# A change to a kernel

A Trainium2 kernel in raw Bass. Each change is traced through the code before it is run; then its result is given, and at the end why.

## The inputs

From the reference program:

~~~python
D_MODEL = 1024
BATCH = 1
SEQ = 2048
DEPTH = 2
GRID_W = 64
CTX_LEN = 256
N_MIXERS = 2
N_A = (DEPTH + 1) // 2
N_B = DEPTH // 2
N_HEADS = 8
NOPE_DIM = 128
ROPE_DIM = 64
V_DIM = 128
Q_LORA = 384
KV_LORA = 256
ATTN_W = N_HEADS * V_DIM
MLA_IN = Q_LORA + KV_LORA + ROPE_DIM + ATTN_W
ROPE_BASE = 10000.0
Q_BLOCK = 128
CONV_W = D_MODEL
CONV_K = 31
CONV_PAD = CONV_K // 2
EPS = 1e-6
kernel_name = "hybrid_mla_conformer_prefix_dit"
_drawn_inputs = setup_inputs
def setup_inputs(seed: int = 0) -> dict:
    key = jax.random.key(seed)
    ks = iter(jax.random.split(key, 32))
    f32 = jnp.float32
    def nrm(shape, scale):
        return jax.random.normal(next(ks), shape, f32) * scale
    d = D_MODEL
    return {
        "x": nrm((BATCH, SEQ, d), 1.0),
        "c": nrm((BATCH, d), 1.0),
        "ctx": nrm((BATCH, CTX_LEN, d), 1.0),
        "c_ctx": nrm((d,), 1.0),
        "w_mod": nrm((DEPTH, d, 3 * d), 0.3 * d ** -0.5),
        "b_mod": nrm((DEPTH, 3 * d), 0.01),
        "g_pre": 1.0 + nrm((DEPTH, d), 0.02),
        "g_post": 1.0 + nrm((DEPTH, d), 0.02),
        "mla_w_in": nrm((N_A, d, MLA_IN), d ** -0.5),
        "mla_g_q": 1.0 + nrm((N_A, Q_LORA), 0.02),
        "mla_w_uq": nrm((N_A, Q_LORA, N_HEADS * (NOPE_DIM + ROPE_DIM)), Q_LORA ** -0.5),
        "mla_g_kv": 1.0 + nrm((N_A, KV_LORA), 0.02),
        "mla_w_ukv": nrm((N_A, KV_LORA, N_HEADS * (NOPE_DIM + V_DIM)), KV_LORA ** -0.5),
        "mla_w_o": nrm((N_A, ATTN_W, d), ATTN_W ** -0.5),
        "cv_w_in": nrm((N_B, d, 3 * CONV_W), d ** -0.5),
        "cv_w_dw": nrm((N_B, CONV_K, 1, CONV_W), CONV_K ** -0.5),
        "cv_b_dw": nrm((N_B, CONV_W), 0.01),
        "cv_g_ln": 1.0 + nrm((N_B, CONV_W), 0.02),
        "cv_b_ln": nrm((N_B, CONV_W), 0.01),
        "cv_w_o": nrm((N_B, CONV_W, d), CONV_W ** -0.5),
    }
def setup_inputs(seed=0):
    import zlib
    import numpy as np
    out = dict(_drawn_inputs(seed))
    spreads = {}
    factors = {'ctx': 5.01,
     'c_ctx': 3.106,
     'b_mod': 3.262,
     'g_pre': 8.0,
     'g_post': 8.0,
     'mla_g_q': 8.0,
     'mla_g_kv': 8.0,
     'cv_b_dw': 46.778,
     'cv_g_ln': 35.909,
     'cv_b_ln': 64.0}
    for name, (base, spread) in spreads.items():
        noise = np.random.default_rng([zlib.crc32(name.encode()), seed]).standard_normal(out[name].shape)
        drawn = base * np.exp(spread * noise) if base else spread * noise
        out[name] = __import__('jax').numpy.asarray(drawn.astype(out[name].dtype))
    for name, factor in factors.items():
        out[name] = (out[name] * factor).astype(out[name].dtype)
    return out
~~~

## The kernel

This version passes the check below. Parts that the changes do not touch are left out, as marked.

~~~python
import itertools
from contextlib import ExitStack
import numpy as np
import concourse.bass as bass
from concourse import mybir
F32 = mybir.dt.float32
F32R = mybir.dt.float32r
ALU = mybir.AluOpType
ACT = mybir.ActivationFunctionType
AXX = mybir.AxisListType.X
P = 128
D = 1024
KD = D // P
SEQ, CTX = 2048, 256
TOK = SEQ + CTX
BLK = 512
NBLK = SEQ // BLK
HEADS, NOPE, ROPE, VDIM = 8, 128, 64, 128
QL, KVL = 384, 256
KQ, KKV = QL // P, KVL // P
CONV_K, PAD = 31, 15
PHASES = 8
CCH = P // PHASES
NCOL = SEQ // PHASES
# ... lines 25 to 28 left out
NKT = TOK // P
NCHUNK = 5
MOD_TILES = 2 * 3 * KD
MOD_FIRST = 2 * KD
MOD_LATER = MOD_TILES - MOD_FIRST
SLOTS = NKT + 1
# ... lines 35 to 43 left out
class Net:
# ... lines 45 to 48 left out
    def sems(self, name, n):
        return [self.sem(f"{name}{i}") for i in range(n)]
# ... lines 51 to 61 stand in the diff
        if at:
            st.enter_context(nc.sbuf_tensor("to_" + name, [P, at // 4], F32))
        return st.enter_context(nc.sbuf_tensor(name, shape, dtype))
def load_first(nc, net, sp, pieces):
    for x in pieces:
        if x < 2 * NCHUNK:
            dst, src, sem = ((net.kr_raw, net.kr, net.s_krin), (net.k_raw, net.kn[0], net.s_k1))[x // NCHUNK]
# ... lines 69 to 118 left out
    return nc.scalar.activation(out, sums, ACT.Sqrt, scale=1.0 / n, bias=net.eps[:])
def split3(nc, out, whi, wlo, xhi, xlo, first, last):
    nc.tensor.matmul(out, whi, xhi, start=first, stop=False)
    nc.tensor.matmul(out, whi, xlo, start=False, stop=False)
    return nc.tensor.matmul(out, wlo, xhi, start=False, stop=last)
# ... lines 124 to 137 left out
def front(nc, net):
    R = BLK // P
# ... lines 140 to 146 left out
    def outputs(t, name):
        kind, i = name[0], int(name[1])
        end = t == LAST
        if kind in "RG":
# ... lines 151 to 170 left out
    with nc.cleanup_on_exit(), ExitStack() as st:
# ... lines 172 to 174 left out
        wst = sb("w", [P, 2, D])
        whi, wlo = sb("whi", [P, 3, D], F32R), sb("wlo", [P, 3, D], F32R)
# ... lines 177 to 182 left out
        hhi, hlo = (h0hi, h1hi), (h0lo, h1lo)
        raw = lat[:, 0:6 * BLK].rearrange("p (m n) -> p m n", m=6)
# ... lines 185 to 199 left out
        ps = st.enter_context(nc.psum_tensor("fr_ps", [P, 4, BLK], F32))
        T = st.enter_context(nc.psum_tensor("fr_T", [P, 2, BLK], F32))
# ... lines 202 to 212 left out
        block = st.enter_context(nc.Block())
# ... lines 214 to 243 left out
            def load_w(g):
                name = seq[g][1]
                c = CHUNKS.index(name if name[0] != "C" else "R" + name[1])
                n = width_of(name)
                sp.dma_start(w_slot(g)[:, 0:n], net.w_front[c, :, 0:n]).then_inc(s_w[g % 3], 16)
# ... lines 249 to 414 left out
            def w_high(g):
                n = width_of(seq[g][1])
                act.wait_ge(s_w[g % 3], 16 * (g // 3 + 1))
                if g >= 3:
                    act.wait_ge(s_out, first_out[g - 2])
                nc.scalar.activation(whi[:, g % 3, 0:n], w_slot(g)[:, 0:n], ACT.Copy).then_inc(s_whi, 1)
# ... lines 421 to 552 left out
            def w_low(g):
                n = width_of(seq[g][1])
                dve.wait_ge(s_whi, g + 1)
                nc.vector.tensor_tensor(wlo[:, g % 3, 0:n], w_slot(g)[:, 0:n], whi[:, g % 3, 0:n].bitcast(F32),
                                        ALU.subtract).then_inc(s_wlo, 1)
# ... lines 558 to 706 left out
def attention(nc, net):
# ... lines 708 to 711 left out
    TAIL = 2
    KEARLY = 2
    with nc.cleanup_on_exit(), ExitStack() as st:
# ... lines 715 to 719 left out
        sb("first", [P, FIRST_BYTES // 4])
# ... lines 721 to 737 left out
        S = st.enter_context(nc.psum_tensor("at_S", [P, NCHUNK, BLK], F32))
        T = st.enter_context(nc.psum_tensor("at_T", [P, 2, BLK], F32))
# ... lines 740 to 745 left out
        s_g = net.sems("at_g_in", 2)
# ... lines 747 to 760 left out
        block = st.enter_context(nc.Block())
        def index(h, j):
            return h * NBH + j
# ... lines 764 to 932 left out
            def step(h, j, n):
                transposes(h, j, n)
                if n > 2:
                    values(h, j, n - 2)
                elif n < 2 and not (isinstance(h, int) and h == 0 and j == 0):
                    values(*((h, j - 1) if j else (h - 1, NBH - 1)), SLOTS - 2 + n)
# ... lines 939 to 1192 left out
            def gate(h, j):
                b = index(h, j)
                pool.wait_ge(s_hi, h * (SLOTS * NBH) + (slots.index("den") + 1 + SLOTS * j))
                pool.wait_ge(s_g[j % 2], h * (16 * NBH // 2) + 16 * (j // 2 + 1))
                if not (isinstance(b, int) and b == 0):
                    pool.wait_ge(s_og, b)
                nc.gpsimd.tensor_tensor(gden[:], den[:], gst[:, j % 2], ALU.mult).then_inc(s_gden, 1)
# ... lines 1200 to 1238 left out
def attn_out(nc, net):
    W = 256
    TB = W // P
    NT = SEQ // P
    R = BLK // P
    W_HIGH, W_LOW = 7, 4
    with nc.cleanup_on_exit(), ExitStack() as st:
        sb = lambda n, s, at: placed(nc, "ao_" + n, s, F32, at)
        whi, wlo, ohi, olo = net.w0hi, net.w0lo, net.o_hi, net.o_lo
# ... lines 1248 to 1253 left out
        ps = st.enter_context(nc.psum_tensor("ao_ps", [P, 3, D], F32))
        T = st.enter_context(nc.psum_tensor("ao_T", [P, 2, BLK], F32))
        s_x, s_st, s_hst = net.sems("ao_x_in", 4), net.sems("ao_stored", 2), net.sems("ao_h_stored", 4)
        s_wlo, s_olo = net.s_w0lo, net.s_olo
# ... lines 1258 to 1262 left out
        block = st.enter_context(nc.Block())
        L = NBLK - 1
# ... lines 1265 to 1352 left out
        def _(dve):
# ... lines 1354 to 1385 left out
        def _(pe):
            def transposes(t, k):
# ... lines 1388 to 1391 left out
                for r in range(width(t) // P):
                    mm = nc.tensor.transpose(T[:, n % 2, r * P:(r + 1) * P],
                                             xn[:, t % 2 * R + r, k * P:(k + 1) * P], net.ident[:])
                mm.then_inc(s_T, 1)
            for n in range(NT):
# ... lines 1397 to 1400 left out
                for h in range(2):
                    c = slice(h * BLK, (h + 1) * BLK)
                    for k in range(KD):
                        if n == 0 and h == 0:
                            pe.wait_ge(s_wlo, k + 1)
                        mm = split3(nc, ps[:, n % 3, c], ohi[:, p, k, tok], olo[:, p, k, tok],
# ... lines 1407 to 1412 left out
            for k in range(KD):
                transposes(L, k)
            pe.wait_ge(s_xn, NT)
            for half in range(2):
                for k in range(half * HK, (half + 1) * HK):
                    mm = nc.tensor.transpose(ps[:, 1, k * P:(k + 1) * P], xn[:, (NT - 1) % (2 * R), k * P:(k + 1) * P],
                                             net.ident[:])
                mm.then_inc(s_Tl, 1)
# ... lines 1421 to 1427 stand in the diff
        sb = lambda n, s, d=F32: st.enter_context(nc.sbuf_tensor("ci_" + n, s, d))
        mine = 2 * NBLK * KD * BLK * 4 + 3 * NCOL * 4
        sb("held", [P, mine // 4])
        wst = net.cw
        whi, wlo = sb("whi", [P, 3, D], F32R), sb("wlo", [P, 3, D], F32R)
        sig = sb("sig", [P, 2, BLK])
        ub = sb("ub", [P, 2, PHASES, BLK // PHASES])
        raw = sb("raw", [P, 4, NCOL])
# ... lines 1436 to 1440 left out
        tw, tb = sb("tap_w", [P, KD, CONV_K]), sb("tap_b", [P, KD])
        zr, d = sb("zr", [P, 2, NCOL]), sb("d", [P, NCOL])
        sb("to_w", [P, (CW_HOME - mine - 57920) // 4 + 3 * D])
        bdw = sb("bdw", [P, GROUPS * CH])
        zb = sb("zb", [P, 2, NCOL])
        ut = sb("ut", [P, SEQ + 2 * PAD + 2])
# ... lines 1447 to 1453 stand in the diff
         s_z, s_zero, s_z0, s_d, s_zs, s_dsq, s_qs, s_ut, s_tap, s_turn) = (net.sem("ci_" + n) for n in (
             "const", "pad", "whi", "wlo", "ab", "g", "sig", "mul", "uhi", "ulo", "bhi", "blo",
             "cv", "z", "zero", "z0", "d", "zs", "dsq", "qs", "ut_in", "tap", "turned"))
        s_h = net.sems("ci_h_in", 2 * (NBLK - 1))
        s_hhi, s_hlo = net.sem("ci_hhi"), net.sem("ci_hlo")
        raw_h = net.h1raw
        NH = NBLK * KD
        CONST = 48
        def home(b):
            return HOMES[b]
        def split_behind(n):
# ... lines 1465 to 1515 stand in the diff
                for half in range(2):
                    k = slice(half * KD // 2, (half + 1) * KD // 2)
                    sp.dma_start(raw_h[:, home(b), k], net.h1[k, :, b * BLK:(b + 1) * BLK].rearrange("k p n -> p k n")
                                 ).then_inc(s_h[2 * b + half], 16)
# ... lines 1520 to 1540 stand in the diff
                    sp.wait_ge(s_cv, n - 2)
                sp.dma_start(band[:, n % 3], net.bands[g * CH + q]).then_inc(s_band[n % 3], 16)
            def store_z(g, q):
                n = nth(g, q)
# ... lines 1545 to 1553 stand in the diff
            def store_turned(i, phase):
                n = i * PHASES + phase
                sp.wait_ge(s_turn, n + 1)
                sp.dma_start(net.z_phases[TAPPED[i], :, phase], zr[:, n % 2]).then_inc(s_acc[n % 2], 16)
            def reload_z(i, q):
                n = i * CH + q
# ... lines 1560 to 1637 stand in the diff
                    act.wait_ge(s_cv, n - 1)
                nc.scalar.activation(uhi[:, q % 2, HALO:HALO + NCOL], raw[:, q % 4], ACT.Copy).then_inc(s_uhi, 1)
                act.wait_ge(s_band[n % 3], 16 * (n // 3 + 1))
                nc.scalar.activation(bhi[:, q % 2], band[:, n % 3], ACT.Copy).then_inc(s_bhi, 1)
            def evict_z(g, q):
                n = nth(g, q)
                act.wait_ge(s_cv, n + 1)
                if n >= 2:
                    act.wait_ge(s_zst[n % 2], 16 * (n // 2))
                    act.wait_ge(s_d, at[BY_PE[(n - 2) // CH], (n - 2) % CH] + 1)
                nc.scalar.activation(zb[:, n % 2], ps[:, 6 + q % 2, 0:NCOL], ACT.Identity,
                                     bias=bdw[:, g * CH + q:g * CH + q + 1]).then_inc(s_z, 1)
            def turn(i, phase):
                n = i * PHASES + phase
                act.wait_ge(s_tap, (i + 1) * CONV_K)
                if n >= 2:
                    act.wait_ge(s_acc[n % 2], 16 * (n // 2))
                if i and phase < 2:
                    act.wait_ge(s_d, at[TAPPED[i - 1], CH - 2 + phase] + 1)
                nc.scalar.activation(zr[:, n % 2], acc[:].rearrange("p (n s) -> p s n", s=PHASES)[:, phase],
                                     ACT.Copy).then_inc(s_turn, 1)
            def square(n):
                act.wait_ge(s_zs, n + 1)
                nc.scalar.activation(d[:], d[:], ACT.Square).then_inc(s_dsq, 1)
# ... lines 1662 to 1670 stand in the diff
            w_high(0, A)
            for n in range(4, KD):
# ... lines 1673 to 1755 stand in the diff
                u = ut[:, t:t + SEQ]
                if t == 0:
                    dve.wait_ge(s_ut, 16 * (i + 1))
                    if i:
                        dve.wait_ge(s_turn, PHASES * i)
                    nc.vector.tensor_scalar(acc[:], u, tw[:, g, 0:1], tb[:, g:g + 1], ALU.mult, ALU.add).then_inc(s_tap, 1)
                else:
# ... lines 1763 to 1771 stand in the diff
            def chunk_sums(g, q, z):
                n = at[g, q]
# ... lines 1774 to 1781 left out
                dve.wait_ge(s_d, n + 1)
                nc.vector.tensor_tensor(zs[:], zs[:], d[:], ALU.add).then_inc(s_zs, 1)
            def banded_sums(g, q):
                n = nth(g, q)
                dve.wait_ge(s_z, n + 1)
                chunk_sums(g, q, zb[:, n % 2])
            def tapped_sums(i, q):
# ... lines 1789 to 1795 stand in the diff
                                        uhi[:, q % 2, HALO:HALO + NCOL].bitcast(F32), ALU.subtract).then_inc(s_ulo, 1)
                dve.wait_ge(s_bhi, n + 1)
                nc.vector.tensor_tensor(blo[:, n % 3], band[:, n % 3], bhi[:, q % 2].bitcast(F32),
                                        ALU.subtract).then_inc(s_blo, 1)
            def h_low(n):
                dve.wait_ge(s_hhi, n + 1)
                nc.vector.tensor_tensor(h_tile(hlo, n), h_tile(raw_h, n), h_tile(hhi, n).bitcast(F32),
                                        ALU.subtract).then_inc(s_hlo, 1)
# ... lines 1804 to 1807 left out
            for n in range(4, KD):
                h_low(n)
# ... lines 1810 to 1813 left out
            nc.vector.memset(zs[:], 0.0)
# ... lines 1815 to 1873 stand in the diff
                pe.wait_ge(s_blo, n + 1)
                if n >= 2:
                    pe.wait_ge(s_z, n - 1)
                for j in range(OFFS):
                    c = slice(j * P, (j + 1) * P)
# ... lines 1879 to 1921 stand in the diff
    NB = SEQ // W
    HK = KD // 2
    PARTS = P // PHASES
    EACH = D // PARTS
    with nc.cleanup_on_exit(), ExitStack() as st:
        sb = lambda n, s, d=F32: st.enter_context(nc.sbuf_tensor("co_" + n, s, d))
        wlo, whi = (sb(n, [P, KD, D], F32R) for n in ("wlo", "whi"))
        z, gt = sb("z", [P, 2, KD, W]), sb("gt", [P, 2, KD, W])
        vhi, vlo = sb("vhi", [P, 2, KD, W], F32R), sb("vlo", [P, 2, KD, W], F32R)
        sb("sums", [P, 3 * NCOL])
        wst = net.w1raw
        phase = net.phase
# ... lines 1934 to 1943 left out
        ps = st.enter_context(nc.psum_tensor("co_ps", [P, 2, D], F32))
# ... lines 1945 to 1953 left out
        block = st.enter_context(nc.Block())
# ... lines 1955 to 1957 left out
        def before(b):
# ... lines 1959 to 1967 left out
        def _(sp):
# ... lines 1969 to 1989 left out
        def _(act):
# ... lines 1991 to 2082 left out
            def gate(b):
                dve.wait_ge(s_gt[b % 2], 32 * (b // 2 + 1))
                for k in parts(b):
                    dve.wait_ge(s_v, KD * b + k.stop)
                    nc.vector.tensor_tensor(v[:, k], v[:, k], gt[:, b % 2, k], ALU.mult).then_inc(s_vg, 1)
# ... lines 2088 to 2249 left out
        net = Net(nc, stack)
        sb = lambda n, s, d=F32: stack.enter_context(nc.sbuf_tensor(n, s, d))
        scratch = lambda n, s: nc.dram_tensor(n, s, F32, kind="Internal").ap()
        net.x, net.ctx, net.c_cols, net.out = io["x"], io["ctx"], io["c_cols"], out
        net.w_mod, net.b_mod, net.g_pre, net.g_post = io["w_mod"], io["b_mod"], io["g_pre"], io["g_post"]
        net.c_rows, net.w_modr, net.w_front, net.g_q, net.g_kv = (
            io[n] for n in ("c_rows", "w_modr", "w_front", "g_q", "g_kv"))
        net.w_o0, net.cv_w_in, net.bands, net.b_dw = io["w_o0"], io["cv_w_in"], io["bands"], io["b_dw"]
        net.tap_w, net.tap_b = io["tap_w"], io["tap_b"]
        net.g_ln, net.b_ln, net.w_o1 = io["g_ln"], io["b_ln"], io["w_o1"]
        net.ident_in, net.phase_in, net.rope_tab = (io[n] for n in ("ident", "phase", "rope_tab"))
        net.gate0 = scratch("silu_gate0", [HEADS, P, SEQ])
        net.qn = scratch("q_nope", [HEADS, P, SEQ])
        net.qr = scratch("q_rope", [HEADS // 2, P, SEQ])
        net.qr_heads = net.qr.rearrange("t (e p) n -> (t e) p n", e=2)
        net.kn = scratch("k_nope", [HEADS, P, TOK])
        net.kr = scratch("k_rope", [P, TOK])
        net.v = scratch("values", [NKT, P, HEADS * VDIM])
        net.og = scratch("attn_gated", [HEADS, P, SEQ])
        net.x1 = scratch("x1", [SEQ, D])
        net.h1 = scratch("h1", [KD, P, SEQ])
        net.u_phases = scratch("u_phases", [KD, P, PHASES, NCOL])
        net.u_rows = scratch("u_rows", [len(TAPPED), P, SEQ])
        net.u_chunks = net.u_phases.rearrange("g (q c) s n -> (g q) (c s) n", c=CCH)
        net.z_phases = scratch("z_phases", [KD, P, PHASES, NCOL])
        net.z_chunks = net.z_phases.rearrange("g (q c) s n -> (g q) (c s) n", c=CCH)
        net.gate1 = scratch("silu_gate1", [KD, P, PHASES, NCOL])
        net.gp_row = scratch("gate_rows", [2 * KD, P])
        net.gp_flat = net.gp_row.rearrange("(l k) p -> l (k p)", l=2)
        net.ident, net.ones = sb("ident", [P, P]), sb("ones", [P, P])
        net.eps = sb("eps", [P, 1])
        net.phase = sb("phase", [P, PHASES])
        net.s_wo1 = net.sems("w_o1_in", KD)
        net.s_cw = net.sems("cv_w_in", 3)
        net.s_w0, net.s_o = net.sems("w_o0_in", KD), net.sems("og_in", 2)
        net.s_w0hi, net.s_w0lo, net.s_ohi, net.s_olo = (net.sem(n) for n in ("w_o0_high", "w_o0_low", "og_high", "og_low"))
        net.s_st = net.sems("fr_stored", 4)
        net.s_q = net.sems("q_in", 2)
        net.s_k1, net.s_krin, net.s_krhi, net.s_kr, net.s_khi, net.s_klo, net.s_qhi, net.s_qlo = (net.sem(n) for n in (
            "first_k_in", "kr_in", "kr_high", "kr_low", "k_high", "k_low", "q_high", "q_low"))
        net.s_ogst, net.s_rowst = net.sems("og_stored", 2), net.sem("rows_stored")
        net.mod = sb("mod", [P, 6 * KD, 2])
        net.amul = sb("amul", [P, 2, KD, 2])
        net.cc = sb("c_silu", [P, KD, 2])
        net.bm = sb("b_mod", [P, MOD_TILES])
        net.gpre, net.gpost = sb("g_pre", [P, 2, KD]), sb("g_post", [P, 2, KD])
        held = NBLK * KD * BLK * 4
        net.w0hi, net.w0lo, net.w0raw = (placed(nc, n, [P, KD, D], d, at) for n, d, at in (
            ("w_o0_hi", F32R, 0), ("w_o0_lo", F32R, 92160), ("w_o0_raw", F32, 92160)))
        net.o_hi, net.o_lo, net.o_raw = (placed(nc, n, [P, 2, KD, NCOL], d, at) for n, d, at in (
            ("og_hi", F32R, 129024), ("og_lo", F32R, 145408), ("og_raw", F32, 145408)))
        net.khi, net.klo, net.krhi, net.krlo = (placed(nc, n, [P, TOK], F32R, FIRST_HOME + 4 * TOK * i)
                                                for i, n in enumerate(("at_khi", "at_klo", "at_krhi", "at_krlo")))
        net.mod_raw = placed(nc, "w_mod_raw", [P, KD, D], F32, 0)
        net.k_raw, net.kr_raw = (placed(nc, n, [P, TOK], F32, FIRST_HOME + 4 * TOK * i)
                                 for i, n in ((1, "k_raw"), (3, "kr_raw")))
        net.qst, net.qrst, net.qhi, net.qlo, net.qr_hl = (
            placed(nc, n, [P, 2, BLK], d, FIRST_HOME + 16 * TOK + 8 * BLK * i) for i, (n, d) in enumerate((
                ("at_qst", F32), ("at_qrst", F32), ("at_qhi", F32R), ("at_qlo", F32R), ("at_qr", F32R))))
# ... lines 2309 to 2391 left out
~~~

## The check

Each version is built for the chip and then run in the instruction-level simulator with its race detector on. The run must end, and the outputs must be finite and agree with the reference within bounds. A version can fail by a data race, a semaphore race, a deadlock, NaN or inf, wrong values, a read of memory that it has not written, or a refusal by the build. The simulator fills memory that was never written with NaN and refuses most reads of bytes that still belong to an earlier tile. The race detector takes semaphore waits and drains, with what follows from them, as order. Queue order serves between TensorE's matmuls and transposes, except in the row-tile case below; on another engine it does not order a compute instruction's write after an earlier compute instruction's read, whatever the distance. It also counts as data races, when nothing orders them, two engines on one PSUM bank and 32-partition quadrant, reads included; two matmuls from different row tiles of one tiling mode into one bank and quadrant; and two Pool instructions in which different Q7 cores both read or both write the same 16 partitions, the cores being counted from each operand's start partition. A wait on an engine's compute instruction covers its earlier compute instructions. Most reads of SBUF or PSUM bytes last written under another tensor's name are refused, padding included.

## Change 1, to the kernel above

~~~diff
--- before.py
+++ after.py
@@ -51,11 +51,17 @@
 CW_HOME = 194560
 HOMES = (0, 1, 3, 2)
 FIRST_HOME = 110592
-TAPPED = (0, 2, 4)
-TURNED_IN = (2, 4, 6)
-SUMMED_IN = (3, 5, 7)
-TAP_STEPS = [(g + a, s, n) for g in (0, 2, 4) for a, row in (
-    (1, (1, 2, 1, 2, 1, 2, 1, 2, 2, 1, 2, 1)), (2, (2, 1, 2, 1, 2, 1, 2, 1, 1))) for s, n in enumerate(row)]
+TAPPED = (0, 1, 3, 4)
+LOAD_AT = ((0, 8), (2, 2), (3, 9), (5, 4))
+TURN_AT = ((2, 3), (3, 10), (5, 5), (7, 1))
+SUM_AT = ((2, 8), (4, 2), (5, 10), (7, 5))
+TAP_RUNS = (((0, 10), (2, 1)), ((2, 5), (3, 8)), ((4, 0), (5, 3)), ((5, 7), (7, 0)))
+STEP_LIST = [(g, s) for g in range(KD) for s in range({6: 10, 7: 8}.get(g, 12))]
+def spread(first, last):
+    run = STEP_LIST[STEP_LIST.index(first):STEP_LIST.index(last) + 1]
+    upto = [CONV_K * k // len(run) for k in range(len(run) + 1)]
+    return [(*x, b - a) for x, a, b in zip(run, upto, upto[1:])]
+TAP_STEPS = [x for run in TAP_RUNS for x in spread(*run)]
 FIRST_BYTES = 16 * TOK + 40 * BLK
 def placed(nc, name, shape, dtype, at):
     with ExitStack() as st:
@@ -1421,7 +1427,6 @@
 def conv_in(nc, net, hhi, hlo, z0, zs, qs):
     GROUPS = D // P
     CH = P // CCH
-    STEPS = 2 * NBLK + NBLK
     BY_PE = tuple(g for g in range(GROUPS) if g not in TAPPED)
     N_TAP = len(TAPPED) * CONV_K
     with nc.cleanup_on_exit(), ExitStack() as st:
@@ -1447,7 +1452,7 @@
         acc = sb("acc", [P, SEQ])
         ps = st.enter_context(nc.psum_tensor("ci_ps", [P, 8, BLK], F32))
         s_w = net.s_cw
-        s_ust, s_gst, s_zst = net.sems("ci_u_stored", 2), net.sems("ci_g_stored", 2), net.sems("ci_z_stored", 2)
+        s_ubst, s_zst = net.sems("ci_product_stored", 2), net.sems("ci_z_stored", 2)
         s_band = net.sems("ci_band_in", 3)
         s_raw, s_zr, s_acc = net.sems("ci_raw_in", 4), net.sems("ci_z_in", 2), net.sems("ci_acc_stored", 2)
         (s_const, s_pad, s_whi, s_wlo, s_ab, s_g, s_sig, s_mul, s_uhi, s_ulo, s_bhi, s_blo, s_cv,
@@ -1465,51 +1470,81 @@
             m = KD + 4 * (n + 1)
             return (range(KD, KD + 4), range(KD + 4, m + 4)) if n == 0 else (range(m, min(m + 4, NH)), range(0))
         block = st.enter_context(nc.Block())
-        B, A, G = range(3)
+        B, A, G, C = range(4)
         def h_tile(t, n):
             return t[:, home(block_of(n // KD)), n % KD]
-        TAIL = ("G0", "G1", 0, 1, 2, "G2", 3, 4, 5, "G3", 6, 7)
         def block_of(i, g=0):
             return (i + NBLK - 1) % NBLK if g == 0 else i
-        def banded_group(g):
-            return g - 1 if g - 1 in BY_PE else None
         def nth(g, q):
             return BY_PE.index(g) * CH + q
-        taps_at = {(g, s): n for g, s, n in TAP_STEPS}
-        def turned_at(g, b):
-            if g not in TURNED_IN or b not in (2, 3):
-                return ()
-            return [(TURNED_IN.index(g), x) for x in range((b - 2) * PHASES // 2, (b - 1) * PHASES // 2)]
-        first_tap = {}
-        done = 0
+        def slot(g, s):
+            return B if (g, s) == (GROUPS - 1, G) else s
+        L = GROUPS - 1
+        TAIL = ((G, L - 1, 2), (G, L, 0), (C, L, 0), (C, L, 1), (G, L, 1), (C, L, 2), (C, L, 3), (C, L, 4), (G, L - 1, 3),
+                (C, L, 5), (C, L, 6), (C, L, 7), (G, L, 2), (G, L, 3))
+        order = []
         for g in range(GROUPS):
-            for s in range(STEPS):
-                first_tap[g, s] = done
-                done += taps_at.get((g, s), 0)
+            for n in range(2 * NBLK):
+                order.append((n % 2, g, n // 2))
+                if g - 1 in BY_PE:
+                    order.append((C, g - 1, n))
+            if g < L:
+                order += [(G, g, b) for b in range(NBLK if g < L - 1 else 2)]
+        order += TAIL
+        products = [x for x in order if x[0] != C]
+        number = {x: n for n, x in enumerate(products)}
+        by_sig = [x for x in products if x[0] != A]
+        by_mul = [x for x in products if x[0] != B]
+        sig_no, mul_no = ({x: n for n, x in enumerate(xs)} for xs in (by_sig, by_mul))
+        def step(g, s):
+            return (s % 2, g, s // 2) if s < 2 * NBLK else (G, g, s - 2 * NBLK)
+        taps_at = {step(g, s): n for g, s, n in TAP_STEPS}
+        first_tap, done = {}, 0
+        for x in products:
+            first_tap[x] = done
+            done += taps_at.get(x, 0)
         assert done == N_TAP
-        def summed_group(g):
-            return next((i for i, b in enumerate(SUMMED_IN) if b == g), None)
-        def lag(g):
-            return 2 if g < GROUPS - 1 else 0
+        load_at = {step(*x): i for i, x in enumerate(LOAD_AT)}
+        turned_at = {step(g, s + e): (i, e) for i, (g, s) in enumerate(TURN_AT) for e in range(2)}
+        summed_at = {}
+        for i, x in enumerate(SUM_AT):
+            for q in range(CH):
+                summed_at[products[number[step(*x)] + q]] = (i, q)
+        reload_at = {products[number[x] - 1]: y for x, y in summed_at.items() if y[1] != 1}
+        reload_at.update({products[number[x] - 2]: y for x, y in summed_at.items() if y[1] == 1})
+        gates = [x for x in products if x[0] == G]
+        gate_no = {x: n for n, x in enumerate(gates)}
+        w1_at = dict(zip(order[order.index((G, L, 1)) + 1:], range(KD)))
+        assert len(w1_at) == KD
         sums = []
-        for g in range(1, GROUPS):
-            c, i = banded_group(g), summed_group(g)
-            for n in range(CH):
-                if c is not None and n:
-                    sums.append((c, n - 1))
-                if i is not None:
-                    sums.append((TAPPED[i], n))
-            if c is not None:
-                sums.append((c, CH - 1))
-        sums += [(GROUPS - 1, q) for q in range(CH)]
+        for x in order:
+            if x[0] == C:
+                sums.append(x[1:])
+            elif x in summed_at:
+                i, q = summed_at[x]
+                sums.append((TAPPED[i], q))
         at = {x: n for n, x in enumerate(sums)}
-        assert len(sums) == GROUPS * CH
+        assert len(at) == len(sums) == GROUPS * CH
+        def parts_at(x):
+            kind, g, b = x
+            if kind == C:
+                return [(g, b + 2)] if b + 2 < CH else []
+            if kind == G and g in BY_PE:
+                if g == L:
+                    return [(g, 0), (g, 1)] if b == 0 else []
+                if g == L - 1:
+                    return [(g, 0), (g, 1)] if b == 1 else []
+                return [(g, b - 2)] if b >= 2 else []
+            return []
+        assert sorted(y for x in order for y in parts_at(x)) == [(g, q) for g in BY_PE for q in range(CH)]
+        def weights_at(x):
+            if x == TAIL[0]:
+                return [(L, G)]
+            return [(x[1] + 1, s) for s in (B, A)] if x[0] == G and x[2] == 0 and x[1] < L else []
         def load_w(sp, g, s):
             sp.dma_start(wst[:, s], net.cv_w_in[g * 3 + s]).then_inc(s_w[s], 16)
         def columns(dram, g, b):
             return dram[g, :, :, b * (BLK // PHASES):(b + 1) * (BLK // PHASES)]
-        def load_u(sp, g, q):
-            sp.dma_start(raw[:, q % 4], net.u_chunks[g * CH + q]).then_inc(s_raw[q % 4], 16)
         @block.sync
         def _(sp):
             for b in range(NBLK - 1):
@@ -1520,21 +1555,27 @@
                 if b == 0:
                     for dst, src in ((bdw, net.b_dw), (tw, net.tap_w), (tb, net.tap_b)):
                         sp.dma_start(dst[:], src).then_inc(s_const, 16)
-            def store_u(g, b):
-                sp.wait_ge(s_mul, g * 8 + (b + 1))
+            def store_u(x):
+                _, g, b = x
+                m, t = mul_no[x], block_of(b, g)
+                sp.wait_ge(s_mul, m + 1)
                 if g in BY_PE:
-                    sp.dma_start(columns(net.u_phases, g, block_of(b, g)), ub[:, b % 2]).then_inc(s_ust[b % 2], 16)
+                    sp.dma_start(columns(net.u_phases, g, t), ub[:, m % 2]).then_inc(s_ubst[m % 2], 16)
                 else:
-                    t = block_of(b, g) * BLK
-                    sp.dma_start(net.u_rows[TAPPED.index(g), :, t:t + BLK],
-                                 ub[:, b % 2].rearrange("p s n -> p (s n)")).then_inc(s_ust[b % 2], 16)
-            def store_gate(g, b):
-                sp.wait_ge(s_mul, g * 8 + (NBLK + b + 1))
-                sp.dma_start(columns(net.gate1, g, b), ub[:, b % 2]).then_inc(s_gst[b % 2], 16)
-            def reload_u(g, q):
-                if q + 4 < CH:
-                    sp.wait_ge(s_ulo, nth(g, q) + 1)
-                    load_u(sp, g, q + 4)
+                    sp.dma_start(net.u_rows[TAPPED.index(g), :, t * BLK:(t + 1) * BLK],
+                                 ub[:, m % 2].rearrange("p s n -> p (s n)")).then_inc(s_ubst[m % 2], 16)
+            def store_gate(x):
+                m = mul_no[x]
+                sp.wait_ge(s_mul, m + 1)
+                sp.dma_start(columns(net.gate1, *x[1:]), ub[:, m % 2]).then_inc(s_ubst[m % 2], 16)
+            def u_stored(g):
+                for b in (NBLK - 2, NBLK - 1):
+                    m = mul_no[A, g, b]
+                    sp.wait_ge(s_ubst[m % 2], 16 * (m // 2 + 1))
+            def load_u(g, q):
+                if q >= 4:
+                    sp.wait_ge(s_ulo, nth(g, q - 4) + 1)
+                sp.dma_start(raw[:, q % 4], net.u_chunks[g * CH + q]).then_inc(s_raw[q % 4], 16)
             def load_band(g, q):
                 n = nth(g, q)
                 if n >= 3:
@@ -1545,9 +1586,7 @@
                 sp.wait_ge(s_z, n + 1)
                 sp.dma_start(net.z_chunks[g * CH + q], zb[:, n % 2]).then_inc(s_zst[n % 2], 16)
             def load_rows(i):
-                g = TAPPED[i]
-                for k in range(2):
-                    sp.wait_ge(s_ust[k], g * 32 + 32)
+                u_stored(TAPPED[i])
                 if i:
                     sp.wait_ge(s_tap, i * CONV_K)
                 sp.dma_start(ut[:, PAD:PAD + SEQ], net.u_rows[i]).then_inc(s_ut, 16)
@@ -1560,78 +1599,79 @@
                 if q == 0:
                     for k in range(2):
                         sp.wait_ge(s_acc[k], 16 * (i + 1) * PHASES // 2)
-                if n >= 2 and q >= 2:
-                    sp.wait_ge(s_d, at[TAPPED[(n - 2) // CH], (n - 2) % CH] + 1)
+                if q >= 2:
+                    sp.wait_ge(s_d, at[TAPPED[i], q - 2] + 1)
                 sp.dma_start(zr[:, n % 2], net.z_chunks[TAPPED[i] * CH + q]).then_inc(s_zr[n % 2], 16)
-            for g in range(GROUPS):
-                c, i, last = banded_group(g), summed_group(g), g == GROUPS - 1
-                if i is not None and last:
-                    reload_z(i, 0)
-                for n in range(CH):
-                    if i is not None and (not last or n + 1 < CH):
-                        reload_z(i, n + 1 if last else n)
-                    if c is not None:
-                        if n + 2 < CH:
-                            load_band(c, n + 2)
-                        reload_u(c, n)
-                        if n:
-                            store_z(c, n - 1)
-                    if not last and n < 3:
-                        sp.wait_ge(s_wlo, g * 3 + (n + 1))
-                        load_w(sp, g + 1, n)
-                    if n % 2:
-                        store_u(g, n // 2)
-                if c is not None:
-                    store_z(c, CH - 1)
-                if g in BY_PE:
-                    for k in range(2):
-                        sp.wait_ge(s_ust[k], g * 32 + 32)
+            def load_w1(k):
+                if k == 0:
+                    sp.wait_ge(s_g, gate_no[G, L, 1] + 1)
+                sp.dma_start(net.w1raw[:, k], net.w_o1[:, k]).then_inc(net.s_wo1[k], 16)
+            for x in order:
+                kind, g, b = x
+                if kind == C:
+                    if b + 3 < CH:
+                        load_band(g, b + 3)
+                    if b + 4 < CH:
+                        load_u(g, b + 4)
+                    store_z(g, b)
+                    if x in w1_at:
+                        load_w1(w1_at[x])
+                    continue
+                n = 2 * b + kind
+                if kind != G and g < L and n < 3:
+                    sp.wait_ge(s_wlo, g * 3 + (n + 1))
+                    load_w(sp, g + 1, n)
+                if kind == A:
+                    store_u(x)
+                done = (L if x == TAIL[0] else g) if x == TAIL[0] or x == (G, g, 0) and g < L else None
+                if done in BY_PE:
+                    u_stored(done)
                     for q in range(4):
-                        load_u(sp, g, q)
-                        if q < 2:
-                            load_band(g, q)
-                else:
-                    load_rows(TAPPED.index(g))
-                if not last:
-                    for b in range(NBLK):
-                        store_gate(g, b)
-                        for x in turned_at(g, b):
-                            store_turned(*x)
-                else:
-                    for x in TAIL:
-                        if isinstance(x, int):
-                            if x + 2 < CH:
-                                load_band(g, x + 2)
-                            reload_u(g, x)
-                            if x == 0:
-                                sp.wait_ge(s_g, (GROUPS - 1) * NBLK + 2)
-                            for k in range(2 * x, min(2 * x + 2, KD)):
-                                sp.dma_start(net.w1raw[:, k], net.w_o1[:, k]).then_inc(net.s_wo1[k], 16)
-                            store_z(g, x)
-                        else:
-                            store_gate(g, int(x[1]))
+                        load_u(done, q)
+                        if q < 3:
+                            load_band(done, q)
+                if kind == G:
+                    store_gate(x)
+                if x in load_at:
+                    load_rows(load_at[x])
+                if x in turned_at:
+                    i, e = turned_at[x]
+                    for phase in range(e * PHASES // 2, (e + 1) * PHASES // 2):
+                        store_turned(i, phase)
+                if x in reload_at:
+                    i, q = reload_at[x]
+                    reload_z(i, q)
+                if x in w1_at:
+                    load_w1(w1_at[x])
             for k in range(2):
-                sp.wait_ge(s_gst[k], 32 * GROUPS)
+                sp.wait_ge(s_ubst[k], 16 * len(by_mul) // 2)
                 sp.wait_ge(s_zst[k], 16 * len(BY_PE) * CH // 2)
         @block.scalar
         def _(act):
             def w_high(g, s):
                 act.wait_ge(s_w[s], g * 16 + 16)
-                if g:
+                if (g, s) == (L, G):
+                    act.wait_ge(s_ab, GROUPS * 2 * NBLK)
+                elif g:
                     if s == G:
                         act.wait_ge(s_g, g * NBLK)
                     else:
                         act.wait_ge(s_ab, g * 2 * NBLK)
-                nc.scalar.activation(whi[:, s], wst[:, s], ACT.Copy).then_inc(s_whi, 1)
+                nc.scalar.activation(whi[:, slot(g, s)], wst[:, s], ACT.Copy).then_inc(s_whi, 1)
             def h_high(n):
                 if n >= KD:
                     act.wait_ge(s_h[(n - KD) // 4], 16)
                 nc.scalar.activation(h_tile(hhi, n), h_tile(raw_h, n), ACT.Copy).then_inc(s_hhi, 1)
-            def sigmoid(g, n, src):
-                if g or n >= 2:
-                    act.wait_ge(s_mul, g * 8 + (n - 1))
-                nc.scalar.activation(sig[:, n % 2], src, ACT.Sigmoid).then_inc(s_sig, 1)
-            def u_high(g, q):
+            def sigmoid(x):
+                n = sig_no[x]
+                if x[0] == B:
+                    act.wait_ge(s_ab, x[1] * 2 * NBLK + 2 * x[2] + 1)
+                else:
+                    act.wait_ge(s_g, gate_no[x] + 1)
+                if n >= 2:
+                    act.wait_ge(s_mul, n - 1)
+                nc.scalar.activation(sig[:, n % 2], ps[:, number[x] % 6], ACT.Sigmoid).then_inc(s_sig, 1)
+            def high_parts(g, q):
                 n = nth(g, q)
                 act.wait_ge(s_raw[q % 4], BY_PE.index(g) * 32 + 16 * (q // 4 + 1))
                 if n >= 2:
@@ -1662,9 +1702,6 @@
             def square_before(g, q):
                 if at[g, q]:
                     square(at[g, q] - 1)
-            def gate(g, b):
-                act.wait_ge(s_g, g * 4 + (b + 1))
-                sigmoid(g, NBLK + b, ps[:, (8 + b) % 6])
             w_high(0, B)
             for n in range(4):
                 h_high(n)
@@ -1673,83 +1710,56 @@
                 h_high(n)
             act.wait_ge(s_const, CONST)
             act.wait_ge(s_pad, 1)
-            for g in range(GROUPS):
-                c, i, last = banded_group(g), summed_group(g), g == GROUPS - 1
-                for n in range(CH):
-                    if g == 0:
-                        for x in split_behind(n)[0]:
-                            h_high(x)
-                    if c is not None:
-                        if n:
-                            evict_z(c, n - 1)
-                            square_before(c, n - 1)
-                        if n + 1 < CH:
-                            u_high(c, n + 1)
-                    if n % 2 == 0:
-                        act.wait_ge(s_ab, g * 8 + (n + 1))
-                        sigmoid(g, n // 2, ps[:, n % 6])
-                    if g == 0:
-                        for x in split_behind(n)[1]:
-                            h_high(x)
-                    if n == 0:
-                        w_high(g, G)
-                    if i is not None and n >= lag(g):
-                        square_before(TAPPED[i], n - lag(g))
-                if c is not None:
-                    evict_z(c, CH - 1)
-                    square_before(c, CH - 1)
-                if not last:
-                    for s in (B, A):
-                        w_high(g + 1, s)
-                if not last:
-                    for b in range(NBLK):
-                        gate(g, b)
-                        if i is not None and b < lag(g):
-                            square_before(TAPPED[i], CH - lag(g) + b)
-                        for x in turned_at(g, b):
-                            turn(*x)
-                        if b == 1 and g in BY_PE:
-                            u_high(g, 0)
-                else:
-                    gate(g, 0)
-                    u_high(g, 0)
-                    u_high(g, 1)
-                    for x in TAIL[1:]:
-                        if isinstance(x, int):
-                            evict_z(g, x)
-                            square_before(g, x)
-                            if x + 2 < CH:
-                                u_high(g, x + 2)
-                        else:
-                            gate(g, int(x[1]))
+            for x in order:
+                kind, g, b = x
+                if kind == C:
+                    evict_z(g, b)
+                    square_before(g, b)
+                    for y in parts_at(x):
+                        high_parts(*y)
+                    continue
+                for y in weights_at(x):
+                    w_high(*y)
+                for y in parts_at(x):
+                    high_parts(*y)
+                late = split_behind(2 * b + kind) if g == 0 and kind != G else ((), ())
+                for y in late[0]:
+                    h_high(y)
+                if kind != A:
+                    sigmoid(x)
+                for y in late[1]:
+                    h_high(y)
+                if x == (B, g, 0) and g < L:
+                    w_high(g, G)
+                if x in summed_at:
+                    i, q = summed_at[x]
+                    square_before(TAPPED[i], q)
+                if x in turned_at:
+                    i, e = turned_at[x]
+                    for phase in range(e * PHASES // 2, (e + 1) * PHASES // 2):
+                        turn(i, phase)
             square(GROUPS * CH - 1)
         @block.vector
         def _(dve):
             def w_low(g, s):
                 dve.wait_ge(s_whi, g * 3 + (s + 1))
-                nc.vector.tensor_tensor(wlo[:, s], wst[:, s], whi[:, s].bitcast(F32), ALU.subtract).then_inc(s_wlo, 1)
-            def product(g, n, dst, src):
-                dve.wait_ge(s_sig, g * 8 + (n + 1))
-                nc.vector.tensor_tensor(dst.rearrange("p s n -> p n s"), src.rearrange("p (n s) -> p n s", s=PHASES),
-                                        sig[:, n % 2].rearrange("p (n s) -> p n s", s=PHASES),
-                                        ALU.mult).then_inc(s_mul, 1)
-            def u_product(g, b, src):
-                if b >= 2:
-                    dve.wait_ge(s_ust[b % 2], g * 32 + 16)
-                elif g:
-                    dve.wait_ge(s_gst[b % 2], g * 32)
-                if g in BY_PE:
-                    product(g, b, ub[:, b % 2], src)
+                nc.vector.tensor_tensor(wlo[:, slot(g, s)], wst[:, s], whi[:, slot(g, s)].bitcast(F32), ALU.subtract).then_inc(s_wlo, 1)
+            def product(x):
+                kind, g, b = x
+                m, src = mul_no[x], ps[:, number[x] % 6]
+                if kind == A:
+                    dve.wait_ge(s_ab, g * 2 * NBLK + 2 * b + 2)
+                if m >= 2:
+                    dve.wait_ge(s_ubst[m % 2], 16 * (m // 2))
+                dve.wait_ge(s_sig, m + 1)
+                if kind == A and g not in BY_PE:
+                    nc.vector.tensor_tensor(ub[:, m % 2].rearrange("p s n -> p (s n)"), src, sig[:, m % 2],
+                                            ALU.mult).then_inc(s_mul, 1)
                 else:
-                    dve.wait_ge(s_sig, g * 8 + (b + 1))
-                    nc.vector.tensor_tensor(ub[:, b % 2].rearrange("p s n -> p (s n)"), src, sig[:, b % 2],
+                    nc.vector.tensor_tensor(ub[:, m % 2].rearrange("p s n -> p n s"),
+                                            src.rearrange("p (n s) -> p n s", s=PHASES),
+                                            sig[:, m % 2].rearrange("p (n s) -> p n s", s=PHASES),
                                             ALU.mult).then_inc(s_mul, 1)
-            def gate(g, b):
-                if b >= 2:
-                    dve.wait_ge(s_gst[b % 2], g * 32 + 16)
-                else:
-                    dve.wait_ge(s_ust[b % 2], g * 32 + 32)
-                product(g, NBLK + b, ub[:, b % 2], ps[:, (8 + b) % 6])
             def tap(n):
                 i, t = n // CONV_K, n % CONV_K
                 g = TAPPED[i]
@@ -1763,9 +1773,6 @@
                     dve.wait_ge(s_tap, n)
                     nc.vector.scalar_tensor_tensor(out=acc[:], in0=u, scalar=tw[:, g, t:t + 1], in1=acc[:], op0=ALU.mult,
                                                    op1=ALU.add).then_inc(s_tap, 1)
-            def run_taps(g, s):
-                for n in range(taps_at.get((g, s), 0)):
-                    tap(first_tap[g, s] + n)
             def add_squares(n):
                 dve.wait_ge(s_dsq, n + 1)
                 nc.vector.tensor_tensor(qs[:], qs[:], d[:], ALU.add).then_inc(s_qs, 1)
@@ -1789,7 +1796,7 @@
                 n = i * CH + q
                 dve.wait_ge(s_zr[n % 2], 16 * (n // 2 + 1))
                 chunk_sums(TAPPED[i], q, zr[:, n % 2])
-            def band_and_low(g, q):
+            def low_parts(g, q):
                 n = nth(g, q)
                 dve.wait_ge(s_uhi, n + 1)
                 nc.vector.tensor_tensor(ulo[:, q % 2, HALO:HALO + NCOL], raw[:, q % 4],
@@ -1815,59 +1822,49 @@
             nc.vector.memset(qs[:], 0.0).then_inc(s_zero, 1)
             dve.wait_ge(s_const, CONST)
             dve.wait_ge(s_zero, 1)
-            for g in range(GROUPS):
-                c, i, last = banded_group(g), summed_group(g), g == GROUPS - 1
-                for n in range(CH):
-                    if c is not None:
-                        if n + 1 < CH:
-                            band_and_low(c, n + 1)
-                        if n:
-                            banded_sums(c, n - 1)
-                    if g == 0:
-                        for x in itertools.chain(*split_behind(n)):
-                            h_low(x)
-                    if n % 2:
-                        dve.wait_ge(s_ab, g * 8 + (n + 1))
-                        u_product(g, n // 2, ps[:, n % 6])
-                    if n == 1:
-                        w_low(g, G)
-                    if i is not None and n >= lag(g):
-                        tapped_sums(i, n - lag(g))
-                    run_taps(g, n)
-                if c is not None:
-                    banded_sums(c, CH - 1)
-                if not last:
-                    for s in (B, A):
-                        w_low(g + 1, s)
-                if not last:
-                    for b in range(NBLK):
-                        gate(g, b)
-                        if i is not None and b < lag(g):
-                            tapped_sums(i, CH - lag(g) + b)
-                        run_taps(g, CH + b)
-                        if b == 2 and g in BY_PE:
-                            band_and_low(g, 0)
-                else:
-                    gate(g, 0)
-                    band_and_low(g, 0)
-                    band_and_low(g, 1)
-                    for x in TAIL[1:]:
-                        if isinstance(x, int):
-                            if x + 2 < CH:
-                                band_and_low(g, x + 2)
-                            banded_sums(g, x)
-                        else:
-                            gate(g, int(x[1]))
+            for x in order:
+                kind, g, b = x
+                if kind == C:
+                    for y in parts_at(x):
+                        low_parts(*y)
+                    banded_sums(g, b)
+                    continue
+                for y in weights_at(x):
+                    w_low(*y)
+                for y in parts_at(x):
+                    low_parts(*y)
+                if g == 0 and kind != G:
+                    for y in itertools.chain(*split_behind(2 * b + kind)):
+                        h_low(y)
+                if kind != B:
+                    product(x)
+                if x == (A, g, 0) and g < L:
+                    w_low(g, G)
+                if x in summed_at:
+                    tapped_sums(*summed_at[x])
+                for n in range(first_tap[x], first_tap[x] + taps_at.get(x, 0)):
+                    tap(n)
             add_squares(GROUPS * CH - 1)
         @block.tensor
         def _(pe):
-            def product(g, s, bank, b):
+            def product(x):
+                kind, g, b = x
+                n, block = number[x], b if kind == G else block_of(b, g)
+                if b == 0:
+                    pe.wait_ge(s_wlo, g * 3 + (kind + 1))
+                if n >= 6:
+                    before = products[n - 6]
+                    if before[0] == B:
+                        pe.wait_ge(s_sig, sig_no[before] + 1)
+                    else:
+                        pe.wait_ge(s_mul, mul_no[before] + 1)
                 for k in range(KD):
-                    if g == 0 and s == B:
-                        pe.wait_ge(s_hlo, (b + 1) % NBLK * KD + k + 1)
-                    mm = split3(nc, ps[:, bank], whi[:, s, k * P:(k + 1) * P], wlo[:, s, k * P:(k + 1) * P],
-                                hhi[:, home(b), k], hlo[:, home(b), k], k == 0, k == KD - 1)
-                return mm
+                    if g == 0 and kind == B:
+                        pe.wait_ge(s_hlo, (block + 1) % NBLK * KD + k + 1)
+                    w = slot(g, kind)
+                    mm = split3(nc, ps[:, n % 6], whi[:, w, k * P:(k + 1) * P], wlo[:, w, k * P:(k + 1) * P],
+                                hhi[:, home(block), k], hlo[:, home(block), k], k == 0, k == KD - 1)
+                mm.then_inc(s_g if kind == G else s_ab, 1)
             def convolve(g, q):
                 n = nth(g, q)
                 pe.wait_ge(s_ulo, n + 1)
@@ -1879,43 +1876,11 @@
                     mm = split3(nc, ps[:, 6 + q % 2, 0:NCOL], bhi[:, q % 2, c], blo[:, n % 3, c], uhi[:, q % 2, j:j + NCOL],
                                 ulo[:, q % 2, j:j + NCOL], j == 0, j == OFFS - 1)
                 mm.then_inc(s_cv, 1)
-            def gate(g, b):
-                n = 8 + b
-                if n % 2 == 0:
-                    pe.wait_ge(s_sig, g * 8 + ((n - 6) // 2 + 1))
+            for x in order:
+                if x[0] == C:
+                    convolve(*x[1:])
                 else:
-                    pe.wait_ge(s_mul, g * 8 + ((n - 6) // 2 + 1))
-                product(g, G, n % 6, b).then_inc(s_g, 1)
-            for g in range(GROUPS):
-                c = banded_group(g)
-                for b in range(NBLK):
-                    for s in (B, A):
-                        n = 2 * b + s
-                        if b == 0:
-                            pe.wait_ge(s_wlo, g * 3 + (s + 1))
-                        if n >= 6:
-                            if s == B:
-                                pe.wait_ge(s_sig, g * 8 + (b - 3 + 1))
-                            else:
-                                pe.wait_ge(s_mul, g * 8 + (b - 3 + 1))
-                        elif g:
-                            if n == 0:
-                                pe.wait_ge(s_sig, (g - 1) * 8 + 4)
-                            else:
-                                pe.wait_ge(s_mul, (g - 1) * 8 + (n + 3))
-                        product(g, s, n % 6, block_of(b, g)).then_inc(s_ab, 1)
-                        if c is not None:
-                            convolve(c, n)
-                pe.wait_ge(s_wlo, g * 3 + 3)
-                if g < GROUPS - 1:
-                    for b in range(NBLK):
-                        gate(g, b)
-                else:
-                    for x in TAIL:
-                        if isinstance(x, int):
-                            convolve(g, x)
-                        else:
-                            gate(g, int(x[1]))
+                    product(x)
 def conv_out(nc, net, z0, zs, qs):
     W = NCOL
     TB = W // P
~~~

### Trace

1. The diff in order.
   - Constants: `TAPPED` goes to (0,1,3,4), with new `LOAD_AT`, `TURN_AT`, `SUM_AT` and `TAP_RUNS`.
   - Semaphores: `s_ust` and `s_gst` merge into `s_ubst[2]`.
   - Schedule: `order`, `products`, `number`, `sig_no`, `mul_no`, `load_at`, `turned_at`, `summed_at`, `reload_at`, `w1_at` and `parts_at` replace the loops.
   - SP: the stores and the loads behind the opening ones are re-issued along `order`, touching `ub`, `raw`, `band`, `zb`, `zr`, `ut`, `wst` and `net.w1raw`.
   - ACT: `slot(7,G)=B` for `whi`, and `sig` is indexed by `sig_no`.
   - DVE: `product` uses `ub[:, m % 2]`, and taps and sums are keyed by product.
   - PE: banks are `number % 6`, with convolutions staying in 6 and 7.

2. Tap counts. `STEP_LIST` gives groups 0–5 twelve steps, group 6 ten and group 7 eight. Run 0 is (0,10)..(2,1), 16 steps, whose `upto` ends at 31. The four runs are disjoint and give 124 = `N_TAP`, so the assert holds. `w1_at` zips the nine entries after (G,7,1) with range(8), giving 8. `parts_at` gives groups 2 and 5 parts 0,1 at G2,G3, group 6 both at G1, group 7 both at G0, and parts 2..7 at C0..C5. Those asserts pass.

3. Weights. Does group 7's gate weight overwrite live data in slot B? `w_high(7,G)` waits `s_ab` >= `GROUPS * 2 * NBLK` = 64, which is all B and A products. `w_low` waits `s_whi` 24. Group 6's late gates still use `whi[:, G]`, untouched. Raw `wst[:, 2]` is reloaded for group 7 only after `s_wlo` 21. PE's (G,7,0) waits `s_wlo` 24. This holds.

4. PSUM banks. Product n waits for product n-6: for a B through `s_sig`, otherwise `s_mul`. Product 6 (B,0,3) waits on product 0 (B,0,0), `s_sig` >= 1. Product 8 (G,0,0) waits on product 2 (B,0,1), `s_sig` >= 2. A gate bank is read by ACT and then by DVE after `s_sig >= m + 1`, so the two readers are ordered. The last, product 63, waits on product 57 in the same way. Banks 6 and 7 keep `s_cv` and `s_z`. No collision.

5. `sig` and `ub`. The i-th non-A product pairs with the i-th non-B product, because no gate falls between B b and A b. `sigmoid` n waits `s_mul` n-1. `ub` slot m%2 waits 16*(m//2), exactly the earlier stores of that slot. At the end, 64 products give 512 per semaphore, matching `16 * len(by_mul) // 2`.

6. Taps and turning. `load_rows(1)` at (2,2) waits `s_tap` 31, and run 0 ends at (2,1). Turning 0 is at (2,3),(2,4), and run 1 starts at (2,5), where the DVE waits `s_turn` 8. Turning 3 at (7,1),(7,2) follows run 3's end at (7,0). `turn` for i=1 waits on `s_d` of the group-0 sums 6 and 7, which are scheduled by (3,3), ahead of (3,10). These close.

7. Reloads of the tapped results. `SUM_AT[0]` = (2,8) = (G,2,0). Its number is 32 (12+12+8). `summed_at` maps product 32 to (0,0), 33 to (0,1), 34 to (0,2), and so on to 39 and (0,7). The comprehension `products[number[x] - 1]: y ... if y[1] != 1` gives 31 to (0,0), 33 to (0,2), 34 to (0,3). Where does q=1 go? `reload_at.update({products[number[x] - 2]: y ... if y[1] == 1})` gives 33-2 = 31 to (0,1). That is the key already holding (0,0). A dict keeps one value, so (0,0) is replaced. The same happens for every i. No other line issues `reload_z(i, 0)`.

8. First effect, at SP product 31, (A,2,3). `reload_z(0, 1)` has n=1. The wait `if q == 0: ... s_acc[k]` is skipped, and `if q >= 2` is skipped. The DMA into `zr[:, 1]` from `net.z_chunks[1]` starts with no wait of its own. The earlier users are `store_turned(0, 6)` and `store_turned(0, 7)`. Store 7 reads `zr[:, 1]`, and both write `net.z_phases[0, :, phase]`. Chunk 1 is channels 16..31 with all eight phases, so it overlaps both stores in DRAM.

9. Is there another order from those stores to this load? `turn` waits `s_acc[n % 2]` for 16*(n//2), at most 48 for n=7, which covers stores 1, 3 and 5; n=6 covers 0, 2 and 4. Nothing waits for 64 before product 31. The SP's next waits are `s_mul` for (A,2,2) and (A,2,3). The latter's DVE product waited on the `ub` store of (A,2,1), issued before any turned store. DVE's `s_turn` 8 is completion of the ACT copies only, not of the stores. The Trainium skill's page on DMA says that two DMAs on one queue are not ordered and that a dependent one must wait on the first's completion semaphore. So the write of `zr[:, 1]` is unordered with store 7's read, and the read of z chunk 1 is unordered with stores 6 and 7.

10. Second effect. `tapped_sums(0, 0)` waits `s_zr[0] >= 16`. The first remaining increment is from `reload_z(0, 2)` at SP product 33, which waits `s_d >= at[0, 0] + 1` = 1. Sum 0 is that same tapped sum, so SP and DVE then wait for each other. That is also certain, but the DVE reaches it at product 32 and the SP at 33, while the unordered load was already issued at 31.

11. Remaining places. The left-out body of `chunk_sums` is not decisive. `evict_z`, `low_parts` and `load_u` keep their slot waits: `load_u(q)` waits `s_ulo` for q-4, and `load_band` waits `s_cv` n-2.

12. Weighing. The key collision removes the only reload that carries the `s_acc` wait. Two consequences are certain: an unordered DMA load against the turned stores, and then a deadlock. The race is met first in the run, so a data-race report is forecast, with a hang as the alternative if races are reported only after the run.

Verdict before the run: it fails with a data race (chance of passing: 2 in 100).

### Result

The version failed with a data race.

~~~text
RaceCondition: Single-core race (core 0)
READ(z_phases) without proper synchronization with prior op WRITE(z_phases) that updates ci_acc_stored0 to 64, but this READ only waited on ci_acc_stored0 >= 48 since its last clear or decrement (160 increments before that are not counted). Both are SDMA packets (numbered per (queue, engine) ring, over the whole run, in the order their producers registered them): prior is packets on HWDGE queue of SP (qSPDynamicHW) engines 0,1,2,3,4,5,6,7,8,9,10,11,12,13,14,15 (#634 on engine 0); current is packets on HWDGE queue of SP (qSPDynamicHW) engines 0,1,2,3,4,5,6,7,8,9,10,11,12,13,14,15 (#638 on engin [cut]
Prior Instruction I-15965 :  SP DMACopy wait:S[ci_turned]>=7 out=[dt.float32@z_phases_set+1536:[[2048, 128], [1, 256]]] in=[dt.float32@ci_zr_set:[[512, 128], [1, 256]]] queue=qSPDynamicHW mode=Copy oob_is_err=True cce_op=AluOpType.bypass single_packet=False ant_dge_precooked=True  update:S[ci_acc_stored0]+=16
Current Instruction I-15972 :  SP DMACopy out=[dt.float32@ci_zr_set+256:[[512, 128], [1, 256]]] in=[dt.float32@z_phases_set+32768:[[256, 128], [1, 256]]] queue=qSPDynamicHW mode=Copy oob_is_err=True cce_op=AluOpType.bypass single_packet=False ant_dge_precooked=True  update:S[ci_z_in1]+=16
~~~

## Trying a fix

Step 7 found it: `reload_at.update` puts q=1 on the key of q=0, product 31. So I-15972, chunk 1 into `ci_zr_set+256`, runs unguarded by the lost `s_acc` wait: `ci_acc_stored0` is known only to 48, while I-15965, store 6, raises it to 64. A repair must bring back `reload_z(i, 0)` ahead of `reload_z(i, 1)`; giving all eight reloads of a group their own keys does it.

~~~diff
--- before.py
+++ after.py
@@ -1511,6 +1511,6 @@
             for q in range(CH):
                 summed_at[products[number[step(*x)] + q]] = (i, q)
-        reload_at = {products[number[x] - 1]: y for x, y in summed_at.items() if y[1] != 1}
-        reload_at.update({products[number[x] - 2]: y for x, y in summed_at.items() if y[1] == 1})
+        reload_at = {products[number[x] - 1]: y for x, y in summed_at.items()}
+        assert len(reload_at) == len(summed_at)
         gates = [x for x in products if x[0] == G]
         gate_no = {x: n for n, x in enumerate(gates)}
~~~

The sums sit on products 32 to 39, 50 to 57, 70 to 77 and 87 to 94, so one product earlier gives 32 distinct keys. Reload 0 waits for every turned store, and reload 1 follows it on SP. Reload q waits for sum q-2, already reached one product before, so no cycle appears. The main risk is a later fault hidden by this one, for instance in the left-out part of `chunk_sums`, whose first sum is now a tapped chunk. Chance of passing: 85 in 100.

The patched version passed the check.

The passing run confirms that 32 separate keys bring back the lost reload and, with it, the wait before chunk 1; the patched version was not run on a chip. It cures the fault and adds no order beyond what the reloads need. It gives up the one product of extra lead that the `update` line meant for q=1. The new `assert` would stop another such collision at build time, and the printed code shows no other place to mend.

## Why change 1 failed

The Trainium skill's page on DMA decides the case: a shared queue does not put a read after an earlier DMA's write, so a DMA that reads what an earlier one wrote must wait for that one's completion semaphore. The old kernel had the same wait in `reload_z`, and it issued q = 0 before q = 1 in every group that summed. A chip could load stale rows too, and the code shows a hang behind the race (not run).

The trace in hindsight. The forecast was right, and by the real cause. Steps 7 and 8 decided it, with what step 9 finds for the read of z chunk 1; these hold.

Step 9 is false in calling the write of `zr[:, 1]` unordered with store 7's read. Within one ring a later packet's write comes after an earlier packet's read, and both DMAs span the same 128 partitions of `zr[:, 1]`, which are split over the engines alike. The report names only `z_phases`, where a read follows a write and no ring gives an order.

Step 4 is false in "The last, product 63, waits on product 57": there are 8 * 12 = 96 products, so the last is 95 and waits on 89.

Step 10 is false in placing the SP's stop at the `s_d` wait of `reload_z(0, 2)`. At (G,2,1) the SP calls `store_gate` first and stops there on `s_mul` >= 22, because the DVE is held in `tapped_sums(0, 0)` before that product. The deadlock itself stands (not run). The patched version does not have it, since `reload_z(0, 0)` is issued at product 31.

To carry over. When a schedule is turned into dictionaries keyed by position, compute the keys of the first few entries and check that no two share one, above all where an entry carries the only wait on behalf of the later ones.
